# A change to a kernel

A Trainium2 kernel in Tile. Each change is traced through the code before it is run; then its result is given, and at the end why.

## The inputs

From the reference program:

~~~python
D_MODEL = 1024
BATCH = 1
SEQ = 256
DEPTH = 2
D_FF = 2816
GDN_HEADS = 8
GDN_DK = 128
GDN_DV = 128
CONV_K = 4
CHUNK = 64
MLA_HEADS = 8
Q_LORA = 384
KV_LORA = 256
QK_NOPE = 128
QK_ROPE = 64
V_HEAD = 128
ROPE_THETA = 10000.0
Q_BLOCK = 128
EPS = 1e-6
N_MOD = 9
GDN_QK = GDN_HEADS * GDN_DK
GDN_V = GDN_HEADS * GDN_DV
GDN_CONV_C = 2 * GDN_QK + GDN_V
MLA_QK = QK_NOPE + QK_ROPE
IN_SIZES = (GDN_CONV_C, GDN_V, GDN_HEADS, GDN_HEADS, Q_LORA, KV_LORA, QK_ROPE, D_MODEL, D_MODEL)
N_IN = GDN_CONV_C + GDN_V + 2 * GDN_HEADS + Q_LORA + KV_LORA + QK_ROPE + 2 * D_MODEL
DEPTH_2 = 4
N_MIXERS = 3
HEAD_DIM = 64
RMS_EPS = 1e-6
NSA_HEADS = 16
NSA_GROUPS = 4
NSA_REP = NSA_HEADS // NSA_GROUPS
NSA_KV = NSA_GROUPS * HEAD_DIM
CMP_BLOCK = 32
CMP_STRIDE = 16
CMP_HIDDEN = 256
SLC_BLOCK = 64
SLC_TOPK = 16
WINDOW = 512
WIN_QBLOCK = 128
NSA_Q_CHUNK = 64
NSA_IN = NSA_HEADS * HEAD_DIM + 6 * NSA_KV + 3 * NSA_HEADS
MOBA_HEADS = 16
MOBA_BLOCK = 256
MOBA_TOPK = 3
CONV_WIDTH = 3
def setup_inputs(seed=0):
    out = dict(first_inputs(seed))
    for name, value in second_inputs(seed + 1).items():
        if name != "x":
            out[name + "_2"] = value
    return out
def setup_inputs(seed=0):
    import zlib
    import numpy as np
    out = dict(_drawn_inputs(seed))
    spreads = {}
    factors = {'mla_q_lat_gain': 5.119,
     'mla_q_norm': 5.249,
     'mla_k_norm': 5.312,
     'norm_final_2': 2.845,
     'nsa_cmp_pos_k_2': 8.0}
    for name, (base, spread) in spreads.items():
        noise = np.random.default_rng([zlib.crc32(name.encode()), seed]).standard_normal(out[name].shape)
        drawn = base * np.exp(spread * noise) if base else spread * noise
        out[name] = __import__('jax').numpy.asarray(drawn.astype(out[name].dtype))
    for name, factor in factors.items():
        out[name] = (out[name] * factor).astype(out[name].dtype)
    return out
~~~

## The kernel

This version passes the check below. Parts that the changes do not touch are left out, as marked.

~~~python
import math
from contextlib import ExitStack
import numpy as np
import concourse.bass as bass
import concourse.tile as tile
from concourse import mybir
F32 = mybir.dt.float32
F32R = mybir.dt.float32r
I32 = mybir.dt.int32
AF = mybir.ActivationFunctionType
ALU = mybir.AluOpType
AX = mybir.AxisListType.X
PSUM = bass.MemoryType.PSUM
D = 1024
KT = D // 128
# ... lines 16 to 30 left out
class Clock:
# ... lines 32 to 59 left out
    def note(self, eng, op, a, kw):
# ... lines 61 to 63 left out
        on = out.tensor.name
# ... lines 65 to 81 left out
        acc = kw.get("accum_out")
# ... lines 83 to 112 left out
class Stream:
    def __init__(self, net):
        self.net = net
        self.units = []
# ... lines 117 to 123 left out
        self.every = 2
    def add(self, src, ku, n, proc=None, parts=128):
        u = Unit()
        u.src, u.ku, u.n, u.proc, u.parts = src, ku, n, proc, parts
        u.st = u.hi = u.lo = None
        u.split = False
# ... lines 130 to 140 left out
    def cols(self, w, c0, n, kts=KT, ku=None, whole=False):
        if ku is None:
            ku = max(1, min(kts, 1024 // n))
        out = []
        v = w.rearrange("(k p) c -> p k c", p=128)
        for k0 in range(0, kts, ku):
            m = min(ku, kts - k0)
            out.append(self.add(v[:, k0:k0 + m, c0:c0 + n], m, n, proc=keep if whole else None))
        return out
# ... lines 150 to 152 left out
        st = net.slot()
        u.st = st[:u.parts, :u.ku * u.n].rearrange("p (k n) -> p k n", n=u.n)
# ... lines 155 to 173 left out
        u.split = True
        u.st = None
# ... lines 176 to 204 left out
        self.net, self.kts = net, kts
# ... lines 206 to 214 left out
        while (t, kt) not in self.have:
# ... lines 216 to 233 left out
class Shifted:
    def __init__(self, acts, first):
        self.a, self.first = acts, first
    def wait(self, t, kt):
        self.a.wait(t, kt + self.first)
    def part(self, t, kt):
        return self.a.part(t, kt + self.first)
# ... lines 241 to 245 left out
        self.acts = Acts(net, KT)
# ... lines 247 to 290 left out
class ColNorm(Norm):
    def __init__(self, net, l, name, sh, sc):
# ... lines 293 to 300 left out
        cols = net.const([128, 3, KT])
        net.nc.vector.tensor_copy(cols, p[:, :3 * KT].rearrange("p (a k) -> p a k", a=3))
        net.nc.vector.tensor_scalar(out=cols[:, 1, :], in0=cols[:, 1, :], scalar1=1.0, scalar2=None, op0=ALU.add)
        self.cols = cols
        self.rep = net.wk()[:, :KT * 32].rearrange("p (k m) -> p k m", m=32)
        net.nc.vector.tensor_copy(self.rep, net.cond[:, :, None].to_broadcast([128, KT, 32]))
        self.units = {}
    def vec(self, t):
# ... lines 309 to 313 left out
        else:
            net.nc.scalar.activation(self.h[t], net.x[t], AF.Copy, scale=rs)
    def proc(self, u, i, kt):
# ... lines 317 to 320 left out
        ps = self.ps
        for k in range(KT):
            c = 32 * (k % 4)
            nc.tensor.matmul(ps[c:c + 32, j * 128:j * 128 + 128], lhsT=self.rep[:, k, :], rhs=u.st[:, k, :],
                             start=(k < 4), stop=(k >= KT - 4), tile_position=(0, c))
        if j == 0:
            return
        rows = net.wk()
        nc.vector.tensor_scalar(out=rows[:, :256], in0=ps[:, :256], scalar1=1.0 / 32.0, scalar2=None, op0=ALU.mult)
        ps = net.bank()
        for j in range(2):
            nc.tensor.matmul(ps[:, 2 * j:2 * j + 2], lhsT=rows[:, j * 128:j * 128 + 128], rhs=net.ones[:, :2],
                             start=True, stop=True)
        o = self.cols[:, 1:3, kt:kt + 1]
        nc.vector.tensor_tensor(out=o, in0=ps[:, :4].rearrange("p (a b) -> p a b", b=2)[:, :, 0:1], in1=o, op=ALU.add)
        o = self.cols[:, 1, kt:kt + 1]
        nc.vector.tensor_tensor(out=o, in0=o, in1=self.cols[:, 0, kt:kt + 1], op=ALU.mult)
    def k(self, kt):
        net, nc = self.net, self.net.nc
        for i in (1, 2):
            net.W.need(self.units[i, kt])
# ... lines 342 to 345 left out
        nc.vector.tensor_scalar(out=m[:, :256], in0=p[:, :256], scalar1=self.cols[:, 1, kt:kt + 1],
                                scalar2=self.cols[:, 2, kt:kt + 1], op0=ALU.mult, op1=ALU.add)
        self.acts.put(m[:, None, :256], kt, 1)
        if kt == KT - 1:
            self.h = [None, None]
class Net:
# ... lines 352 to 360 left out
        self.W = Stream(self)
# ... lines 362 to 369 left out
    def slot(self, dt=F32):
        return self.pool.tile([128, 1024], dt, tag="s", name=self._name("s"))
    def wk(self, dt=F32):
        return self.wpool.tile([128, 512], dt, tag="w", name=self._name("w"))
# ... lines 374 to 387 left out
    def bg(self, gen):
        self.bgs.append([gen, 0.0, False])
    def _advance(self, b):
# ... lines 391 to 395 left out
        if d is None:
            d = ()
        elif not isinstance(d, (tuple, list)):
# ... lines 399 to 425 left out
    def drain_bg(self, gen=None):
        while any(gen is None or b[0] is gen for b in self.bgs):
# ... lines 428 to 430 left out
        mm(ps, lhsT=xh, rhs=wh, start=first, stop=False)
        mm(ps, lhsT=xh, rhs=wl, start=False, stop=False)
        mm(ps, lhsT=xl, rhs=wh, start=False, stop=last)
    @staticmethod
    def order(n, front, tail):
        seq = [(0, i) for i in range(front)] + [(1, i) for i in range(front)]
        for i in range(front, n - tail):
            seq += [(0, i), (1, i)]
        m = max(front, n - tail)
        return seq + [(0, i) for i in range(m, n)] + [(1, i) for i in range(m, n)]
    def dense_tok(self, acts, groups, kts, front=0, tail=0, mids=None, after=None):
        seq = []
        for g, us in enumerate(groups):
            k0 = 0
            for u in us:
                seq.append((g, u, k0, u is us[-1]))
                k0 += u.ku
        ps = {}
        mids = dict(mids or {})
        for j, (t, i) in enumerate(self.order(len(seq), front, tail)):
            if j in mids:
                mids.pop(j)()
            g, u, k0, end = seq[i]
            for k in range(u.ku):
                acts.wait(t, k0 + k)
            self.W.need(u)
            if (g, t) not in ps:
                ps[g, t] = self.bank()
            for k in range(u.ku):
                kt = k0 + k
                self.mm3(ps[g, t][:, :u.n], *acts.part(t, kt), u.hi[:, k, :], u.lo[:, k, :], kt == 0, kt == kts - 1)
            u.uses += 1
            if u.uses == 2:
                self.W.done(u)
            if end and after is not None:
                after(g, t, ps.pop((g, t)))
            self.tick()
        for j in sorted(mids):
            mids[j]()
    def dense_both(self, acts, units, tail=0, mids=None, after=None):
        n = len(units)
        ps = {}
        mids = dict(mids or {})
        for j, (t, i) in enumerate(self.order(n, 0, tail)):
            if j in mids:
                mids.pop(j)()
            u = units[i]
            acts.wait(t, i)
            self.W.need(u)
            xh, xl = acts.part(t, i)
            mm = self.nc.tensor.matmul
            for g in range(2):
                if i == 0:
                    ps[g, t] = self.bank()
                c = slice(g * 512, g * 512 + 512)
                mm(ps[g, t], lhsT=xh, rhs=u.hi[:, 0, c], start=(i == 0), stop=False)
                mm(ps[g, t], lhsT=xh, rhs=u.lo[:, 0, c], start=False, stop=False)
            for g in range(2):
                c = slice(g * 512, g * 512 + 512)
                mm(ps[g, t], lhsT=xl, rhs=u.hi[:, 0, c], start=False, stop=(i == n - 1))
            u.uses += 1
            if u.uses == 2:
                self.W.done(u)
            if i == n - 1:
                for g in range(2):
                    after(g, t, ps.pop((g, t)))
            self.tick()
        for j in sorted(mids):
            mids[j]()
    def dense_by_k(self, norm, groups, after):
        G = range(len(groups))
        ps = {(g, t): self.bank() for g in G for t in range(2)}
        acts = norm.acts
        where = [(i, k) for i, u in enumerate(groups[0]) for k in range(u.ku)]
        norm.k(0)
        for kt in range(KT):
            for g in G:
                if g == self.NEXT and kt + 1 < KT:
# ... lines 509 to 512 left out
                for t in range(2):
                    self.mm3(ps[g, t][:, :u.n], *acts.part(t, kt), u.hi[:, k, :], u.lo[:, k, :], kt == 0, kt == KT - 1)
# ... lines 515 to 517 left out
        for g in G:
            for t in range(2):
                after(g, t, ps.pop((g, t)))
    def dense_feat(self, acts, u):
        for k in range(u.ku):
            for t in range(2):
                acts.wait(t, k)
        self.W.need(u)
        ps = self.bank()[:, :256]
        mm = self.nc.tensor.matmul
        for k in range(u.ku):
            xh, xl = acts.whole(k)
            wh, wl = u.hi[:, k, :], u.lo[:, k, :]
            mm(ps, lhsT=wh, rhs=xh, start=(k == 0), stop=False)
            mm(ps, lhsT=wh, rhs=xl, start=False, stop=False)
            mm(ps, lhsT=wl, rhs=xh, start=False, stop=(k == u.ku - 1))
            if k % 4 == 3 and k < u.ku - 1:
                self.tick()
        self.W.done(u)
        return ps
# ... lines 538 to 566 left out
    def load_T(self, rows, n, dst=None):
        raw = self.wk()
        self.nc.sync.dma_start(raw[:n, :128], rows)
        p = self.bank()
        self.nc.tensor.transpose(p[:, :n], raw[:n, :128], self.ident[:n, :n])
        if dst is None:
# ... lines 573 to 575 left out
    def residual(self, t, n, ps, gate, norm):
        nc = self.nc
        c = slice(n * 512, n * 512 + 512)
        x = self.x[t]
        if gate is None:
            nc.vector.tensor_tensor(out=x[:, c], in0=ps, in1=x[:, c], op=ALU.add)
        else:
            tmp = self.wk()
            nc.vector.tensor_tensor(out=tmp, in0=ps, in1=gate[:, c], op=ALU.mult)
            nc.vector.tensor_tensor(out=x[:, c], in0=tmp, in1=x[:, c], op=ALU.add)
        if norm is not None:
            norm.half(t, n)
            if n == 1:
# ... lines 589 to 606 stand in the diff
    NEXT = 0
    def ffn_units(self, w1, w3, w2, by_k=None):
        W = self.W
        if by_k is None:
            first = [W.cols(w, 0, self.FIRST) for w in (w1, w3)]
        else:
            groups = ((w1, 0), (w3, 0), (w1, self.FIRST))
            first = [[] for _ in groups]
            k0 = 0
# ... lines 616 to 623 left out
            by_k(KT)
            first.append(W.cols(w3, self.FIRST, self.FIRST))
        rest = [[W.cols(w, c, 128)[0] for w in (w1, w3)] for c in range(len(first) // 2 * self.FIRST, FF, 128)]
        dn = [W.cols(w2, n * 512, 512, kts=FKT) for n in range(2)]
        return first, rest, dn
    def ffn(self, plan, norm, gate_fn, norm_fn):
        nc = self.nc
        first, rest, dn = plan
        h = norm.acts
        gT = Acts(self, FKT)
        sg = {}
        nf = self.FIRST // 128
        def tr(j, t):
            y = sg.pop((j, t))
# ... lines 638 to 642 left out
        def after(g, t, ps):
            j = g // 2
            if g % 2 == 0:
                sg[j, t] = self.wk()
                nc.scalar.activation(sg[j, t][:, :self.FIRST], ps[:, :self.FIRST], AF.Silu)
                return
            y = sg[j, t][:, :self.FIRST]
            nc.vector.tensor_tensor(out=y, in0=ps[:, :self.FIRST], in1=y, op=ALU.mult)
            self.bg(tr(j, t))
        if isinstance(norm, ColNorm):
            self.dense_by_k(norm, first[:3], after)
            self.dense_tok(h, first[3:], KT, after=lambda g, t, ps: after(3, t, ps))
        else:
            norm.T(0)
            self.dense_tok(h, first, KT, front=6, mids={6: lambda: norm.T(1)}, after=after)
        for f, (ug, uu) in enumerate(rest):
            c = slice(f % 2 * 256, f % 2 * 256 + 256)
            if f % 2 == 0:
                y = self.wk()
            nc.scalar.activation(y[:, c], self.dense_feat(h, ug), AF.Silu)
            self.tick()
            nc.vector.tensor_tensor(out=y[:, c], in0=self.dense_feat(h, uu), in1=y[:, c], op=ALU.mult)
            if f % 2 == 1:
                gT.put(y.rearrange("p (k n) -> p k n", n=256), len(first) // 2 * nf + f - 1, 2)
# ... lines 667 to 675 stand in the diff
            if st["n"] is not None:
                st["n"].T(0)
        total = 2 * sum(len(u) for u in dn)
        self.dense_tok(gT, dn, FKT, tail=6, mids={6: prep, total - 2: early}, after=after_dn)
        return st["n"]
    def run(self):
        a, nc = self.a, self.nc
        self.setup()
        self.cond = self.load_T(a["c"].rearrange("a (k p) -> (a k) p", p=128), KT)
        self.x = [self.slot() for _ in range(2)]
        for t in range(2):
            nc.sync.dma_start(self.x[t], a["x"][0, t * 128:t * 128 + 128, :])
        nc.scalar.activation(self.cond, self.cond, AF.Silu)
        plans = []
        for kind, i in self.plan:
            plans.append(getattr(self, "plan_" + kind)(i))
            self.W.flush()
        norm = self.norm_of(0)
        for t in range(2):
            norm.half(t, 0)
            norm.half(t, 1)
            norm.vec(t)
        for s, (kind, i) in enumerate(self.plan):
            norm = getattr(self, "run_" + kind)(i, plans[s], norm, lambda s=s: self.norm_of(s + 1))
# ... lines 700 to 704 left out
    def gain_row(self, vec):
        g = self.slot()
        self.row_bcast(vec, D, g)
# ... lines 708 to 713 left out
    def run_ffn(self, i, plan, norm, norm_fn):
        return self.ffn(plan, norm, lambda: None, norm_fn)
# ... lines 716 to 719 left out
    def run_final(self, i, plan, norm, norm_fn):
        return None
    def plan_conv(self, i):
        a, W = self.a, self.W
        w = a["conv_w_in_2"][0]
        ins = []
        for j in range(KT):
            ins.append([W.cols(w, b * D + j * 128, 128)[0] for b in (1, 2, 0)])
        outs = W.cols(a["conv_w_out_2"][0], 0, D)
# ... lines 729 to 732 left out
    def run_conv(self, i, plan, norm, norm_fn):
# ... lines 734 to 737 left out
        h = norm.acts
        o = Acts(self, KT)
        cw = self.convw
        for j in range(KT):
            ps = []
            for u in ins[j]:
                ps.append(self.dense_feat(h, u))
# ... lines 745 to 749 left out
            nc.scalar.activation(y, z, AF.Copy, scale=cw[:, 16 + j:17 + j])
# ... lines 751 to 756 left out
        norm.acts = h = None
        return self.out_proj(o, outs, lambda: None, norm_fn)
    def softmax_rows(self, ps, mask, out, mx):
        self.nc.vector.tensor_tensor_reduce(out=out, in0=ps, in1=mask, scale=1.0, scalar=-3.0e38, op0=ALU.add,
                                            op1=ALU.max, accum_out=mx)
    def plan_moba(self, i):
        a, W = self.a, self.W
        w = a["moba_w_in_2"][0]
        v = [W.cols(w, 2 * D + n * 512, 512) for n in range(2)]
        qk = [[W.cols(w, b * D + j * 128, 128)[0] for b in range(2)] for j in range(KT)]
        outs = W.cols(a["moba_w_out_2"][0], 0, D)
# ... lines 768 to 770 left out
    def run_moba(self, i, plan, norm, norm_fn):
        nc = self.nc
        vu, qk, outs = plan
        h = norm.acts
        V = [self.slot() for _ in range(2)]
        def after(g, t, ps):
            nc.scalar.activation(V[t][:, g * 512:g * 512 + 512], ps, AF.Copy)
        norm.T(0)
        self.dense_tok(h, vu, KT, front=6, mids={6: lambda: norm.T(1)}, after=after)
        o = Acts(self, KT)
        self.budget["p"] = 4
        for j in range(KT):
            t = self.wk()
            for b, u in enumerate(qk[j]):
                ps = self.dense_feat(h, u)
                nc.scalar.activation(t[:, b * 256:b * 256 + 256], ps, AF.Copy)
                self.tick()
            self.bg(self.moba_pair(t, V, j, o))
        norm.acts = h = None
        self.budget["p"] = 2
        return self.out_proj(o, outs, lambda: None, norm_fn)
    def moba_pair(self, t, V, j, o):
# ... lines 793 to 796 left out
        ps = [self.bank() for _ in range(2)]
        for q0, c0, n in ((0, 0, 128), (128, 128, 256)):
            for s in range(2):
                r = slice(64 * s, 64 * s + 64)
# ... lines 801 to 803 left out
        for s in range(2):
# ... lines 805 to 809 left out
            for q, c in enumerate((slice(0, 128), slice(128, 384))):
                nc.scalar.activation(p[:, c], p[:, c], AF.Exp, bias=mx[:, 2 + q:3 + q], scale=0.125,
# ... lines 812 to 814 left out
            for q, (c, n) in enumerate(((slice(0, 128), 128), (slice(128, 384), 256))):
                nc.gpsimd.tensor_tensor(out=p[:, c], in0=p[:, c], in1=rs[:, q:q + 1].to_broadcast([128, n]),
# ... lines 817 to 841 left out
    NSA_ORDER = "v1 k0 q0 v0 q1 raw0 q2 raw1 q3 k1 c0 q4 c1 q5 q6 q7".split()
    def plan_nsa(self, i):
        a, W = self.a, self.W
        j = i // 3
        w = a["nsa_w_in_2"][j]
        P = {}
        def feat(c0, m):
            return W.cols(w, c0 + m * 128, 128)[0]
        for it in self.NSA_ORDER:
            what, n = it[:-1], int(it[-1])
            if what == "v":
                P[it] = W.cols(w, (1792, 2304)[n], (256, 304)[n])
            elif what == "k":
                P[it] = [feat(c, n) for c in (1536, 2048)]
            elif what == "q":
                P[it] = feat(0, n)
            elif what == "raw":
                P[it] = [feat((1024, 1280)[n], m) for m in range(2)]
            else:
                P[it] = W.cols(a[("nsa_cmp_k_w1_2", "nsa_cmp_v_w1_2")[n]][j], 0, 256, kts=16, whole=True)
        P["out"] = W.cols(a["nsa_w_out_2"][j], 0, D)
        return P
    def norm_nsa(self, i):
# ... lines 865 to 868 left out
        for kv, n in enumerate(("nsa_cmp_k_w2_2", "nsa_cmp_v_w2_2")):
            for dup in range(2):
                nc.sync.dma_start(
                    w2[:, kv * 256:kv * 256 + 256].rearrange("p (k m) -> p k m", m=128)[:, :, dup * 64:dup * 64 + 64],
# ... lines 873 to 875 left out
    def blocks(self, src, pos, res):
# ... lines 877 to 892 left out
        nc.vector.tensor_tensor(out=f3, in0=f3, in1=pos[:, :, None].to_broadcast([128, 16, 60]), op=ALU.add)
        res["b"] = f3
    def compress(self, blk, units):
# ... lines 896 to 898 left out
        ps = self.bank()
        k0 = 0
        for u in units:
# ... lines 902 to 915 left out
    def gelu_T(self, w, res):
# ... lines 917 to 921 left out
        nc.scalar.activation(y, y, AF.Tanh, scale=math.sqrt(2.0 / math.pi))
# ... lines 923 to 929 left out
        nc.scalar.activation(hT[:, :120], p[:, :120], AF.Copy, scale=0.5)
        res["h"] = hT[:, :120].rearrange("p (k m) -> p k m", m=60)
    def cmp_keys(self, w, cw2, C):
# ... lines 933 to 936 left out
        ps = self.bank()
# ... lines 938 to 942 left out
        for s in range(2):
            r = slice(64 * s, 64 * s + 64)
# ... lines 945 to 957 left out
        ps = self.bank()
# ... lines 959 to 965 left out
    def run_nsa(self, i, P, norm, norm_fn):
        nc = self.nc
        h = norm.acts
# ... lines 969 to 971 left out
        KH, KL = ([self.slot(F32R).rearrange("p (g b n) -> p g b n", g=2, b=2) for _ in range(2)] for _ in range(2))
        o = Acts(self, KT)
        Q = [self.slot().rearrange("p (j n) -> p j n", n=256) for _ in range(2)]
        O = [self.slot().rearrange("p (j n) -> p j n", n=256) for _ in range(2)]
# ... lines 976 to 978 left out
        self.W.pool = self.NSA_POOL
        def values(n, u, **kw):
            def after(g, t, ps):
                nc.scalar.activation(V[:, n, t, :], ps[:, :256], AF.Copy)
                if n == 1:
                    nc.scalar.activation(gates[:, t, :], ps[:, 256:304], AF.Tanh, scale=0.5)
            self.dense_tok(h, [u], KT, after=after, **kw)
        def keys(m, us):
            for b, u in enumerate(us):
                ps = self.dense_feat(h, u)
                for gh in range(2):
                    r, r2 = slice(64 * gh, 64 * gh + 64), slice(64 - 64 * gh, 128 - 64 * gh)
# ... lines 991 to 996 left out
        def query(j, u):
            ps = self.dense_feat(h, u)
# ... lines 999 to 1001 left out
            self.bg(self.nsa_pair(q, KH[j // 4][:, gh], KL[j // 4][:, gh], V, gates, j, O[j // 4][:, j % 4, :], C))
            C["q"].add(j)
            self.tick()
        def raw(n, us):
            r = self.wk().rearrange("p (m n) -> p m n", m=2)
            for m, u in enumerate(us):
                ps = self.dense_feat(h, u)
                nc.scalar.activation(r[:, m, :], ps, AF.Copy)
                self.tick()
            self.bg(self.blocks(r, pos[n], blk[n]))
        def compress(n, us):
            w = self.compress(blk[n], us)
            self.bg(self.cmp_values(w, cw2, C) if n else self.cmp_keys(w, cw2, C))
            C["n"] = C.get("n", 0) + 1
            if C["n"] == 2:
                for g in range(4):
                    self.bg(self.nsa_cmp(g, Q, gates, C, O, o))
        norm.T(0)
        for i, it in enumerate(self.NSA_ORDER):
            n = int(it[-1])
            if i == 0:
                front = len(P[it])
                values(n, P[it], front=front, mids={front: lambda: norm.T(1)})
# ... lines 1025 to 1027 left out
            else:
                {"v": values, "k": keys, "q": query, "raw": raw, "c": compress}[it[:-1]](n, P[it])
        norm.acts = h = None
        self.budget["p"] = 2
        norm = self.out_proj(o, P["out"], lambda: None, norm_fn)
        self.W.pool = 0
        return norm
    def stack(self, q):
        nc = self.nc
        st = self.wk(F32R).rearrange("p (s n) -> p s n", s=2)
        for s in range(2):
            r, r2 = slice(64 * s, 64 * s + 64), slice(64 - 64 * s, 128 - 64 * s)
# ... lines 1040 to 1043 left out
    def nsa_pair(self, q, KH, KL, V, gates, j, O, C):
# ... lines 1045 to 1049 left out
        st = self.stack(q)
        yield st, KH, KL
        prob = [self.slot() for _ in range(2)]
        P1 = [p[:, 0:512].rearrange("p (b n) -> p b n", b=2) for p in prob]
        P0 = [p[:, 512:768].rearrange("p (b n) -> p b n", b=2) for p in prob]
        for t in (1, 0):
            yield from self.take(2)
            ps = [self.bank() for _ in range(2)]
# ... lines 1058 to 1063 left out
            mx, nb, sm = (self.sm([128, 2, 2]) for _ in range(3))
# ... lines 1065 to 1070 left out
            for s in range(2):
                p = (P0, P1)[t][s]
                for b in range(2):
                    nc.scalar.activation(p[:, b, :], p[:, b, :], AF.Exp, bias=nb[:, b, s:s + 1], scale=0.125,
# ... lines 1075 to 1078 left out
            for s in range(2):
# ... lines 1080 to 1084 left out
                else:
                    nc.gpsimd.tensor_tensor(out=p, in0=p, in1=sm[:, :, s:s + 1].to_broadcast([128, 2, n]), op=ALU.mult)
# ... lines 1087 to 1113 left out
    def nsa_cmp(self, g, Q, gates, C, O, o):
# ... lines 1115 to 1138 left out
        nc.vector.tensor_tensor(out=x, in0=bv[:, :, :, :n], in1=self.cmp_mask[:, :, None, :].to_broadcast(full),
# ... lines 1140 to 1143 left out
        nc.vector.tensor_tensor(out=x, in0=x, in1=mx[:, :, :, None].to_broadcast(full), op=ALU.subtract)
        nc.scalar.activation(x, x, AF.Exp, scale=0.125)
# ... lines 1146 to 1150 left out
        nc.vector.tensor_tensor(out=x, in0=x, in1=sm[:, :, :, None].to_broadcast(full), op=ALU.mult)
# ... lines 1152 to 1161 left out
        bs = [self.bank() for _ in range(2)]
        for r in range(4):
            rr = slice(32 * r, 32 * r + 32)
# ... lines 1165 to 1170 left out
    def ada(self, l, p, now=False):
        if (l, p) not in self.ada_p:
            st = {"left": KT}
            w = self.a["ada_w"][l]
            def proc(u, kt, st=st):
                nc = self.nc
                if kt == 0:
                    st["acc"] = acc = self.slot()
                    nc.gpsimd.memset(acc, 0.0)
# ... lines 1180 to 1187 stand in the diff
                    st["units"].append(self.W.add(
                        w[kt * 128:kt * 128 + 128, p * D:p * D + D].rearrange("p (k n) -> p k n", k=1), 1, D,
                        proc=lambda u, kt=kt: proc(u, kt)))
                if now:
                    make()
                else:
                    self.W.queue.append(make)
            self.ada_p[l, p] = st
        return self.ada_p[l, p]
    def ada_rows(self, l, p, fn):
        st = self.ada_p[l, p]
        for u in st["units"]:
            self.W.need(u)
        acc = st.pop("acc")
        hi, lo = self.slot(F32R), self.slot(F32R)
        for n in range(2):
            c = slice(n * 512, n * 512 + 512)
            self.nc.scalar.activation(hi[:, c], acc[:, c], AF.Copy)
            self.nc.vector.tensor_sub(lo[:, c], acc[:, c], hi[:, c])
        for n in range(2):
            c = slice(n * 512, n * 512 + 512)
# ... lines 1209 to 1212 left out
    def ada_gate(self, l, p):
        g = self.slot()
        def fn(n, ps):
            self.nc.scalar.activation(g[:, n * 512:n * 512 + 512], ps, AF.Copy, scale=0.5, bias=0.5)
        self.ada_rows(l, p, fn)
        return g
    def ada_norm(self, l, name, sh, sc):
        g = self.gain_row(self.a[name][l])
        b = self.slot()
        def fg(n, ps):
            c = slice(n * 512, n * 512 + 512)
            self.nc.vector.scalar_tensor_tensor(out=g[:, c], in0=ps, scalar=1.0, in1=g[:, c], op0=ALU.add,
                                                op1=ALU.mult)
        def fb(n, ps):
            self.nc.scalar.activation(b[:, n * 512:n * 512 + 512], ps, AF.Copy)
        self.ada_rows(l, sc, fg)
        self.ada_rows(l, sh, fb)
        return Norm(self, g, b)
    def plan_ffn1(self, l):
        a = self.a
        W = self.W
# ... lines 1234 to 1240 stand in the diff
            v = a["ada_w"][l].rearrange("(k p) c -> p k c", p=128)
            def by_k(kt):
                if kt == KT:
                    queue()
                    return
                for i, p in ((1, 1), (2, 0)):
                    c = p * D + kt * 128
                    self.col_units[i, kt] = W.add(v[:, :, c:c + 128], KT, 128,
                                                  proc=lambda u, i=i, kt=kt: self.col_norm.proc(u, i, kt))
# ... lines 1250 to 1254 left out
    def norm_ffn1(self, l):
# ... lines 1256 to 1258 left out
        self.col_norm.units = self.col_units
        return self.col_norm
    def run_ffn1(self, l, plan, norm, norm_fn):
        return self.ffn(plan, norm, lambda: self.ada_gate(l, 2), norm_fn)
    def plan_ffn2(self, l):
# ... lines 1264 to 1270 left out
        self.W.every = 2
# ... lines 1272 to 1274 left out
    def run_ffn2(self, l, plan, norm, norm_fn):
        return self.ffn(plan, norm, lambda: self.ada_gate(l, 8), norm_fn)
    cc = None
    def setup_mix(self):
# ... lines 1279 to 1326 left out
        for shift, dst in ((0.25, self.cc), (0.0, self.sn)):
            nc.vector.tensor_scalar(out=k, in0=ang, scalar1=1.0 / (2 * math.pi), scalar2=shift, op0=ALU.mult,
                                    op1=ALU.add)
            nc.vector.tensor_scalar(out=k, in0=k, scalar1=magic, scalar2=None, op0=ALU.add)
            nc.vector.tensor_scalar(out=k, in0=k, scalar1=-magic, scalar2=None, op0=ALU.add)
            for i, c in enumerate((c1, c2, c3)):
                nc.vector.scalar_tensor_tensor(out=r, in0=k, scalar=-c, in1=(r if i else ang), op0=ALU.mult,
                                               op1=ALU.add)
            nc.vector.tensor_scalar(out=r, in0=r, scalar1=shift * 2 * math.pi, scalar2=lim, op0=ALU.add, op1=ALU.min)
# ... lines 1336 to 1362 stand in the diff
        return P
    def norm_mix(self, l):
        a, nc = self.a, self.nc
        if self.cc is None:
            self.setup_mix()
        self.gconv = self.load_T(a["gdn_conv"][l].rearrange("j (k p) -> (j k) p", p=128), 96, self.wk()[:, :96])
        rows = self.slot()
        o = 0
        self.rows = {}
        for nm, n in (("mla_q_lat_gain", 384), ("mla_kv_lat_gain", 256), ("mla_q_norm", 192), ("mla_k_norm", 192)):
            self.rows[nm] = rows[:, o:o + n]
            self.row_bcast(a[nm][l], n, self.rows[nm])
            o += n
        r2 = self.wk()
        for nm, o, n in (("gdn_out_gain", 0, 128), ("gdn_a_log", 128, 8), ("gdn_dt_bias", 136, 8)):
            self.rows[nm] = r2[:, o:o + n]
            self.row_bcast(a[nm][l], n, self.rows[nm])
        gain = self.rows["gdn_out_gain"]
        nc.vector.tensor_scalar(out=gain, in0=gain, scalar1=0.5, scalar2=None, op0=ALU.mult)
        return self.ada_norm(l, "norm_mix", 3, 4)
    def run_mix(self, l, P, norm, norm_fn):
        nc = self.nc
        self.W.ring = 7
        self.W.pool = 0
        h = norm.acts
        lat = [self.slot() for _ in range(2)]
        def after_lat(g, t, ps):
            nc.scalar.activation(lat[t][:, g * 360:g * 360 + 360], ps[:, :360], AF.Copy)
        norm.T(0)
        self.dense_tok(h, P["lat"], KT, front=8, mids={8: lambda: norm.T(1)}, after=after_lat)
        G = {"z": [self.slot() for _ in range(2)]}
        latT = Acts(self, 5)
        kpe = self.wk()
        self.bg(self.gdn_pre(l, lat, G))
# ... lines 1397 to 1421 stand in the diff
                    for s in range(1, 4):
                        tap = (3 - s) * 24 + ft
                        nc.vector.scalar_tensor_tensor(out=y[:, s:], in0=ps[:, :256 - s], scalar=cw[:, tap:tap + 1],
# ... lines 1425 to 1455 stand in the diff
            c = slice(g * 512, g * 512 + 512)
            nc.vector.scalar_tensor_tensor(out=y[t][:, c], in0=sg["ga"][t][:, c], scalar=1.0, in1=ps, op0=ALU.add,
                                           op1=ALU.mult)
        self.dense_both(oa, P["wa"], after=after_a)
        yT = Acts(self, KT)
        def after_b(g, t, ps):
            c = slice(g * 512, g * 512 + 512)
            tmp = self.wk()
            nc.vector.scalar_tensor_tensor(out=tmp, in0=sg["gb"][t][:, c], scalar=1.0, in1=ps, op0=ALU.add,
                                           op1=ALU.mult)
            nc.vector.tensor_tensor(out=y[t][:, c], in0=tmp, in1=y[t][:, c], op=ALU.add)
            def tr():
                yield y[t]
                p = self.bank()
                for k in range(4):
                    kk = g * 4 + k
# ... lines 1472 to 1481 stand in the diff
        w = self.wk()
        beta, x, e, s, s2, acc, g = (w[:, i * 16:i * 16 + 16].rearrange("p (t h) -> p t h", t=2) for i in range(7))
        A = w[:, 112:120]
        gc = w[:, 128:160].rearrange("p (k h) -> p k h", k=4)
        nc.scalar.activation(A, self.rows["gdn_a_log"], AF.Exp)
        for t in range(2):
            nc.scalar.activation(beta[:, t, :], lat[t][:, 0:8], AF.Tanh, scale=0.5)
            nc.vector.tensor_tensor(out=x[:, t, :], in0=lat[t][:, 8:16], in1=self.rows["gdn_dt_bias"], op=ALU.add)
        nc.vector.tensor_scalar(out=beta, in0=beta, scalar1=0.5, scalar2=0.5, op0=ALU.mult, op1=ALU.add)
        nc.vector.scalar_tensor_tensor(out=s, in0=x, scalar=-1.0, in1=x, op0=ALU.mult, op1=ALU.max)
        nc.scalar.activation(e, s, AF.Exp, scale=-1.0)
# ... lines 1493 to 1496 left out
        nc.vector.tensor_scalar(out=acc, in0=s2, scalar1=2.0 / 17.0, scalar2=None, op0=ALU.mult)
        for k in (15, 13, 11, 9, 7, 5, 3):
            nc.vector.scalar_tensor_tensor(out=acc, in0=acc, scalar=2.0 / k, in1=s2, op0=ALU.add, op1=ALU.mult)
        nc.vector.scalar_tensor_tensor(out=acc, in0=acc, scalar=2.0, in1=s, op0=ALU.add, op1=ALU.mult)
        nc.vector.scalar_tensor_tensor(out=acc, in0=x, scalar=0.0, in1=acc, op0=ALU.max, op1=ALU.add)
        nc.vector.scalar_tensor_tensor(out=g, in0=acc, scalar=-1.0, in1=A[:, None, :].to_broadcast([128, 2, 8]),
                                       op0=ALU.mult, op1=ALU.mult)
        Gm = [self.slot().rearrange("p (h n) -> p h n", n=128) for _ in range(2)]
        for t in range(2):
            nc.vector.tensor_tensor(out=Gm[t], in0=self.upto[:, None, :].to_broadcast([128, 8, 128]),
                                    in1=g[:, t, :, None].to_broadcast([128, 8, 128]), op=ALU.mult)
        yield Gm
        ps = self.bank()
        mm(ps[:, 0:16], lhsT=self.upto, rhs=g.rearrange("p t h -> p (t h)"), start=True, stop=True)
        mm(ps[:, 16:24], lhsT=self.after_, rhs=g[:, 0, :], start=True, stop=True)
        nc.scalar.activation(gc[:, 0:2, :], ps[:, 0:16].rearrange("p (k h) -> p k h", k=2), AF.Copy, scale=-1.0)
        nc.scalar.activation(gc[:, 2, :], ps[:, 16:24], AF.Copy)
        E0 = [self.slot().rearrange("p (h k n) -> p h k n", h=4, k=2) for _ in range(2)]
# ... lines 1515 to 1518 left out
        for t in range(2):
            for hb in range(2):
                R = self.bank()
                Rv = R.rearrange("p (h n) -> p h n", n=128)
                mm(R, lhsT=self.ones, rhs=Gm[t][:, hb * 4:hb * 4 + 4, :].rearrange("p h n -> p (h n)"), start=True,
                   stop=True)
                m = self.wk().rearrange("p (h n) -> p h n", n=128)
                nc.vector.tensor_tensor(out=m, in0=Rv, in1=self.lower_neg[:, None, :].to_broadcast([128, 4, 128]),
# ... lines 1527 to 1531 left out
        for hb in range(2):
            for k in range(4):
                hh = hb * 4 + k
                nc.scalar.activation(E0[hb][:, k, 0, :], ms[hb][:, k, :], AF.Exp, bias=gc[:, 0, hh:hh + 1])
                nc.scalar.activation(E0[hb][:, k, 1, :], Rs[2 + hb][:, k, :], AF.Exp, bias=gc[:, 2, hh:hh + 1])
                nc.scalar.activation(E1[:, hh, :], ms[2 + hb][:, k, :], AF.Exp, bias=gc[:, 1, hh:hh + 1])
        self.give(2)
        G["beta"], G["E0"], G["E1"] = beta, E0, E1
    def gdn_batch(self, hb, f, G, oa):
# ... lines 1541 to 1543 left out
        while "E1" not in G:
            yield ()
        hs = slice(hb * 4, hb * 4 + 4)
        beta = G["beta"]
        def per_head(v):
            return v[:, :, None].to_broadcast([128, 4, 128])
# ... lines 1550 to 1573 left out
        E0, E1 = G["E0"][hb], G["E1"][:, hs, :]
        nc.gpsimd.tensor_tensor(out=E0, in0=E0, in1=C[:, 0, :, None, None].to_broadcast([128, 4, 2, 128]),
# ... lines 1576 to 1588 left out
        for rhs, dst, k1 in ((kf, N0, 0), (qf, Q0, 1)):
            for z in range(2):
                b = self.bank()
                for k in range(2):
                    hh = 2 * z + k
                    mm(b[:, k * 256:k * 256 + 256], lhsT=kf[:, hh, 0:128], rhs=rhs[:, hh, :], start=True, stop=True)
# ... lines 1595 to 1601 left out
        G["E0"][hb] = E0 = E1 = None
# ... lines 1603 to 1605 left out
        for b in range(4):
            r = slice(32 * b, 32 * b + 32)
# ... lines 1608 to 1612 left out
        nc.vector.tensor_tensor(out=X, in0=nv, in1=self.lv[:, 0, None, :].to_broadcast([128, 8, 32]), op=ALU.mult)
        nc.vector.scalar_tensor_tensor(out=Pm, in0=X, scalar=-1.0,
                                       in1=self.id32[:, None, :].to_broadcast([128, 8, 32]), op0=ALU.mult,
                                       op1=ALU.add)
        nc.vector.transpose(out=XP[:, 0:256], in_=XP[:, 256:512])
        for s in range(4):
            eng = nc.vector if s == 0 else nc.gpsimd
            eng.tensor_tensor(out=NL[:, s], in0=nv, in1=self.lv[:, s + 1, None, :].to_broadcast([128, 8, 32]),
# ... lines 1621 to 1623 left out
        for s in range(4):
            yield XP, NL
            b = self.bank()
            for m in range(8):
                for k in range(4):
                    r = slice(32 * k, 32 * k + 32)
# ... lines 1630 to 1634 left out
            for m in range(8):
                for k in range(4):
                    r = slice(32 * k, 32 * k + 32)
# ... lines 1638 to 1643 left out
        for b in range(4):
            r = slice(32 * b, 32 * b + 32)
            nc.gpsimd.tensor_copy(PF[r, :, r], Pm[r])
        def off(m, rows, cols):
            return N0[rows, m, cols] if m < 4 else N1[rows, 0, m - 4, cols]
        b = self.bank()
        Y = self.wk()
        for m in range(8):
            for c in range(2):
                r, r2 = slice(64 * c, 64 * c + 32), slice(64 * c + 32, 64 * c + 64)
# ... lines 1654 to 1658 left out
        for c in range(2):
            r2 = slice(64 * c + 32, 64 * c + 64)
# ... lines 1661 to 1664 left out
        for m in range(8):
            y = slice(m * 32, m * 32 + 32)
            for c in range(2):
                r, r2 = slice(64 * c, 64 * c + 32), slice(64 * c + 32, 64 * c + 64)
                mm(b[r, y], lhsT=Y[r2, y], rhs=Pm[r2, m, :], start=True, stop=True, tile_position=(64 * c + 32, 64 * c))
            mm(b[32:64, y], lhsT=Pm[32:64, m, :], rhs=Y[32:64, y], start=True, stop=True)
        for c in range(2):
            r, r2 = slice(64 * c, 64 * c + 32), slice(64 * c + 32, 64 * c + 64)
            nc.scalar.activation(PF[r, :, r2], b[r, :256].rearrange("p (m n) -> p m n", n=32), AF.Copy, scale=-1.0)
        nc.scalar.activation(xv[32:64, :, 0:32], b[32:64, :256].rearrange("p (m n) -> p m n", n=32), AF.Copy,
                             scale=-1.0)
# ... lines 1676 to 1678 left out
        top, bot = slice(0, 64), slice(64, 128)
# ... lines 1680 to 1689 left out
        nc.scalar.activation(PF[top, :, bot], b[top, :].rearrange("p (m n) -> p m n", n=64), AF.Copy, scale=-1.0)
# ... lines 1691 to 1704 left out
        po = [self.bank() for _ in range(2)]
# ... lines 1706 to 1713 left out
        for k in range(4):
            c = slice(k * 128, k * 128 + 128)
# ... lines 1716 to 1720 left out
        for t in range(2):
# ... lines 1722 to 1725 left out
            nc.scalar.activation(w, o, AF.Square, scale=128.0 ** -0.5)
# ... lines 1727 to 1735 left out
        for t in range(2):
            z = G["z"][t][:, hb * 512:hb * 512 + 512]
# ... lines 1738 to 1740 left out
        for t in range(2):
# ... lines 1742 to 1744 left out
            oa.put(h4(b), hb * 4, 4, t)
    def rope(self, out, x, t, nh, eng):
# ... lines 1747 to 1749 left out
        eng.tensor_tensor(out=b[:, :, 0:32], in0=x[:, :, 32:64], in1=self.sn[:, t, None, 0:32].to_broadcast(bc),
                          op=ALU.mult)
        eng.tensor_tensor(out=b[:, :, 32:64], in0=x[:, :, 0:32], in1=self.sn[:, t, None, 32:64].to_broadcast(bc),
                          op=ALU.mult)
        eng.tensor_tensor(out=out, in0=x, in1=self.cc[:, t, None, :].to_broadcast([128, nh, 64]), op=ALU.mult)
        eng.tensor_tensor(out=out, in0=out, in1=b, op=ALU.add)
    def mla_pre(self, l, lat, latT, kpe, G):
# ... lines 1757 to 1760 left out
        for t in range(2):
            ss = self.sm([128, 2])
            junk = self.wk()
            nc.scalar.activation(junk[:, :384], lat[t][:, 16:400], AF.Square, scale=384.0 ** -0.5,
                                 accum_out=ss[:, 0:1])
            nc.scalar.activation(junk[:, :256], lat[t][:, 400:656], AF.Square, scale=1.0 / 16.0,
# ... lines 1767 to 1926 left out
~~~

## The check

Each version is built for the chip and then run in the instruction-level simulator with its race detector on. The run must end, and the outputs must be finite and agree with the reference within bounds. A version can fail by a data race, a semaphore race, a deadlock, NaN or inf, wrong values, a read of memory that it has not written, or a refusal by the build. The simulator fills memory that was never written with NaN and refuses most reads of bytes that still belong to an earlier tile. Tile gives a tile its slot at its first write; tiles of one tag take their slots in the order in which the code first writes them, while other ready work may be reordered; a deadlock over slots is found when the kernel is built.

## Change 1, to the kernel above

~~~diff
--- before.py
+++ after.py
@@ -589,18 +589,24 @@
                 norm.vec(t)
         else:
             nc.sync.dma_start(self.out[t * 128:t * 128 + 128, c], x[:, c])
-    def out_proj(self, acts, units, gate_fn, norm_fn, tail=4, lead=2):
-        st = {}
+    @staticmethod
+    def preparer(st, gate_fn, norm_fn):
         def prep():
             st["n"] = norm_fn()
             st["g"] = gate_fn()
+        return prep
+    def out_proj(self, acts, units, gate_fn, norm_fn, tail=4, lead=2, st=None):
+        prep = None
+        if st is None:
+            st = {}
+            prep = self.preparer(st, gate_fn, norm_fn)
         def after(g, t, ps):
             self.residual(t, g, ps, st["g"], st["n"])
         def early():
             if st["n"] is not None:
                 st["n"].T(0)
         n = 2 * len(units)
-        self.dense_both(acts, units, tail, mids={1: prep, n - tail + lead: early}, after=after)
+        self.dense_both(acts, units, tail, mids={1: prep, n - tail + lead: early} if prep else {n - tail + lead: early}, after=after)
         return st["n"]
     FIRST = 512
     FIRST_KU = (1,) * KT
@@ -667,9 +673,7 @@
             self.tick()
         norm.acts = h = None
         st = {}
-        def prep():
-            st["n"] = norm_fn()
-            st["g"] = gate_fn()
+        prep = self.preparer(st, gate_fn, norm_fn)
         def after_dn(g, t, ps):
             self.residual(t, g, ps, st["g"], st["n"])
         def early():
@@ -1180,8 +1184,17 @@
                     b = self.a["ada_b"][l:l + 1, p * D:p * D + D]
                     nc.gpsimd.dma_start(acc[0:1, :], b)
                 acc = st["acc"]
-                nc.vector.scalar_tensor_tensor(out=acc, in0=u.st[:, 0, :], scalar=self.cond[:, kt:kt + 1], in1=acc,
-                                               op0=ALU.mult, op1=ALU.add)
+                x, c = u.st[:, 0, :], self.cond[:, kt:kt + 1]
+                if self.ADA_POOL == 0:
+                    nc.vector.scalar_tensor_tensor(out=acc, in0=x, scalar=c, in1=acc, op0=ALU.mult, op1=ALU.add)
+                    return
+                if self.ADA_POOL == 1:
+                    nc.scalar.activation(x, x, AF.Copy, scale=c)
+                elif self.ADA_POOL == 2:
+                    nc.gpsimd.tensor_scalar(out=x, in0=x, scalar1=c, scalar2=None, op0=ALU.mult)
+                else:
+                    nc.gpsimd.tensor_tensor(out=x, in0=x, in1=c.to_broadcast([128, D]), op=ALU.mult)
+                nc.gpsimd.tensor_tensor(out=acc, in0=acc, in1=x, op=ALU.add)
             st["units"] = []
             for kt in range(KT):
                 def make(kt=kt):
@@ -1234,7 +1247,7 @@
         W.every = 2
         by_k = None
         def queue():
-            for p in (2, 4, 3):
+            for p in self.ADA1:
                 self.ada(l, p)
         if self.plan[0] == ("ffn1", l):
             self.col_units = {}
@@ -1336,27 +1349,32 @@
             nc.vector.tensor_scalar(out=r, in0=r, scalar1=-lim, scalar2=None, op0=ALU.max)
             nc.scalar.activation(dst[:, :, 32:64], r.rearrange("p (t n) -> p t n", t=2), AF.Sin)
             nc.scalar.activation(dst[:, :, 0:32], dst[:, :, 32:64], AF.Copy, scale=(1.0 if shift else -1.0))
-    MIX_ORDER = (("ga", 0), ("up", 0), ("ga", 1), ("up", 1), ("gb", 0), ("up", 2), ("gb", 1), ("up", 3))
+    PREP = 4
+    ADA1 = (2, 4, 3)
+    EVERY = 3
+    ADA_POOL = 3
+    MIX_ORDER = "z0 z1 qkv0 qkv1 ga0 up0 ga1 up1 gb0 up2 gb1 up3".split()
     def plan_mix(self, l):
         a, W = self.a, self.W
         self.ada(l, 4, True)
         self.ada(l, 3, True)
         for p in (5, 7, 6):
             self.ada(l, p)
-        W.every = 4
+        W.every = self.EVERY
         w = a["w_in"][l]
         P = {}
         P["lat"] = [W.cols(w, 4096, 360), W.cols(w, 4456, 360)]
         def qkv(h):
             return [W.cols(w, b * D + h * 128, 128)[0] for b in range(3)]
-        P["z"] = [W.cols(w, 3072 + n * 512, 512) for n in range(2)]
-        P["qkv"] = [qkv(h) for h in range(8)]
-        for what, n in self.MIX_ORDER:
-            if what == "up":
-                P[what, n] = (W.cols(a["mla_w_q_up"][l], n * 384, 384, kts=3),
-                              W.cols(a["mla_w_kv_up"][l], n * 512, 512, kts=2))
+        for it in self.MIX_ORDER:
+            what, n = it[:-1], int(it[-1])
+            if what == "qkv":
+                P[it] = [qkv(h) for h in range(n * 4, n * 4 + 4)]
+            elif what == "up":
+                P[it] = (W.cols(a["mla_w_q_up"][l], n * 384, 384, kts=3),
+                         W.cols(a["mla_w_kv_up"][l], n * 512, 512, kts=2))
             else:
-                P[what, n] = W.cols(w, (4816 if what == "ga" else 5840) + n * 512, 512)
+                P[it] = W.cols(w, {"z": 3072, "ga": 4816, "gb": 5840}[what] + n * 512, 512)
         P["wa"] = W.cols(a["w_branch_a"][l], 0, D)
         P["wb"] = W.cols(a["w_branch_b"][l], 0, D)
         P["out"] = W.cols(a["w_out"][l], 0, D)
@@ -1397,25 +1415,26 @@
         pre = self.mla_pre(l, lat, latT, kpe, G)
         self.bg(pre)
         lat = None
-        def after_z(g, t, ps):
-            c = slice(g * 512, g * 512 + 512)
-            zt = G["z"][t][:, c]
-            th = self.wk()
-            nc.scalar.activation(th, ps, AF.Tanh, scale=0.5)
-            nc.vector.scalar_tensor_tensor(out=zt, in0=th, scalar=1.0, in1=ps, op0=ALU.add, op1=ALU.mult)
-            z3 = zt.rearrange("p (h n) -> p h n", n=128)
-            gr = self.rows["gdn_out_gain"][:, None, :].to_broadcast([128, 4, 128])
-            nc.gpsimd.tensor_tensor(out=z3, in0=z3, in1=gr, op=ALU.mult)
-        self.dense_tok(h, P["z"], KT, after=after_z)
         oa = Acts(self, KT)
         ob = Acts(self, KT)
         cw = self.gconv
-        for hb in range(2):
+        kv = Shifted(latT, 3)
+        sg = {}
+        def z(n, us):
+            def after(g, t, ps):
+                zt = G["z"][t][:, n * 512:n * 512 + 512]
+                th = self.wk()
+                nc.scalar.activation(th, ps, AF.Tanh, scale=0.5)
+                nc.vector.scalar_tensor_tensor(out=zt, in0=th, scalar=1.0, in1=ps, op0=ALU.add, op1=ALU.mult)
+                z3 = zt.rearrange("p (h n) -> p h n", n=128)
+                gr = self.rows["gdn_out_gain"][:, None, :].to_broadcast([128, 4, 128])
+                nc.gpsimd.tensor_tensor(out=z3, in0=z3, in1=gr, op=ALU.mult)
+            self.dense_tok(h, [us], KT, after=after)
+        def qkv(hb, us):
             f = [self.slot().rearrange("p (h n) -> p h n", n=256) for _ in range(3)]
             for hh in range(4):
                 for b in range(3):
-                    u = P["qkv"][hb * 4 + hh][b]
-                    ps = self.dense_feat(h, u)
+                    ps = self.dense_feat(h, us[hh][b])
                     ft = b * 8 + hb * 4 + hh
                     y = f[b][:, hh, :]
                     nc.scalar.activation(y, ps, AF.Copy, scale=cw[:, 72 + ft:73 + ft])
@@ -1425,31 +1444,27 @@
                                                        in1=y[:, s:], op0=ALU.mult, op1=ALU.add)
                     nc.scalar.activation(y, y, AF.Silu)
                     self.tick()
-            gen = self.gdn_batch(hb, f, G, oa)
-            self.bg(gen)
-            f = None
-        sg = {}
-        def gate(nm, n):
-            if nm not in sg:
-                sg[nm] = [self.slot() for _ in range(2)]
-            def after(g, t, ps):
-                nc.scalar.activation(sg[nm][t][:, n * 512:n * 512 + 512], ps, AF.Tanh, scale=0.5)
-            self.dense_tok(h, [P[nm, n]], KT, after=after)
-        kv = Shifted(latT, 3)
-        def up(c):
+            self.bg(self.gdn_batch(hb, f, G, oa))
+        def gate(nm):
+            def run(n, us):
+                if nm not in sg:
+                    sg[nm] = [self.slot() for _ in range(2)]
+                def after(g, t, ps):
+                    nc.scalar.activation(sg[nm][t][:, n * 512:n * 512 + 512], ps, AF.Tanh, scale=0.5)
+                self.dense_tok(h, [us], KT, after=after)
+            return run
+        def up(c, us):
             hp = {}
             def after_q(g, t, ps):
                 self.mla_q(hp, t, ps)
             def after_kv(g, t, ps):
                 self.mla_kv(hp, t, ps, kpe, G)
-            self.dense_tok(latT, [P["up", c][0]], 3, after=after_q)
-            self.dense_tok(kv, [P["up", c][1]], 2, after=after_kv)
+            self.dense_tok(latT, [us[0]], 3, after=after_q)
+            self.dense_tok(kv, [us[1]], 2, after=after_kv)
             self.bg(self.mla_pair(c, hp, ob))
-        for what, n in self.MIX_ORDER:
-            if what == "up":
-                up(n)
-            else:
-                gate(what, n)
+        does = {"z": z, "qkv": qkv, "ga": gate("ga"), "gb": gate("gb"), "up": up}
+        for it in self.MIX_ORDER:
+            does[it[:-1]](int(it[-1]), P[it])
         norm.acts = h = latT = kv = None
         y = [self.slot() for _ in range(2)]
         def after_a(g, t, ps):
@@ -1472,10 +1487,13 @@
                     nc.tensor.transpose(p[:, k * 128:k * 128 + 128], y[t][:, kk * 128:kk * 128 + 128], self.ident)
                 yT.put(p.rearrange("p (k n) -> p k n", n=128), g * 4, 4, t)
             self.bg(tr())
-        self.dense_both(ob, P["wb"], tail=3, after=after_b)
+        st = {}
+        gate_fn = lambda: self.ada_gate(l, 5)
+        prep = self.preparer(st, gate_fn, norm_fn)
+        self.dense_both(ob, P["wb"], tail=3, mids={self.PREP: prep}, after=after_b)
         self.W.ring = 8
         self.W.pool = 0
-        return self.out_proj(yT, P["out"], lambda: self.ada_gate(l, 5), norm_fn)
+        return self.out_proj(yT, P["out"], gate_fn, norm_fn, st=st)
     def gdn_pre(self, l, lat, G):
         nc = self.nc
         mm = nc.tensor.matmul
~~~

### Trace

1. Hunks in diff order.
   - `preparer` becomes a static method. `out_proj` accepts a ready `st` and then omits mid 1.
   - `ffn` uses `preparer`.
   - `proc` in `ada` (tag "s": stage slot `u.st`, slot `acc`) takes the `ADA_POOL == 3` branch, two GpSimd multiplies/adds over [128, 1024].
   - `plan_ffn1` loops over `self.ADA1`.
   - `plan_mix` has `W.every` 4 → 3, and string keys.
   - `run_mix` turns the z, qkv, gate and up code into a dispatch over `MIX_ORDER`.
   - The tail of `run_mix` runs `prep` at step 4 of the `wb` product. It touches slots for the gain, shift, gate, hi and lo, plus PSUM banks.

2. `preparer(st, gate_fn, norm_fn)` returns a closure that writes `st["n"]`, then `st["g"]`. In `ffn` the dict is the same `st` that `after_dn` and `early` read. For `out_proj` without `st`, `prep` is made and the mids are `{1: prep, n - tail + lead: early}`, as before. A plain truth test on a function object picks this branch correctly. These two hunks change no emitted instruction.

3. Does `out_proj` with `st` read a missing key? In `run_mix`, `mids={self.PREP: prep}` is consumed inside `dense_both(ob, ...)`. `wb` has ku = max(1, min(8, 1)) = 1, so 8 units and 16 steps. Step 4 exists, and `mids.pop(4)()` runs before the call returns. `out_proj` then uses the filled `st`, and `early` at 16 - 4 + 2 = 14 finds `st["n"]`. Both keys are written before the first `residual`.

4. Operands of the ADA branch. `x = u.st[:, 0, :]` is [128, 1024] F32 in a tag "s" slot, and `c = self.cond[:, kt:kt + 1]` is [128, 1]. The multiply is `nc.gpsimd.tensor_tensor(out=x, in0=x, in1=c.to_broadcast([128, D]), op=ALU.mult)`. All operands are SBUF: `x` is loaded by DMA into a `slot()`, and `cond` is the output of an in-place Silu activation that `load_T` filled. GpSimd's ban on PSUM in the Trainium skill's PSUM page therefore is not met. A broadcast [128, 1] input to a GpSimd `tensor_tensor` also stands in `moba_pair`. Output and input coincide element for element.

5. Could the in-place write spoil a later reader of the stage? `add` gives each kt its own unit, and the `proc` lambda binds `kt=kt`. The only uses of an ada unit's data in printed code are inside `proc`; `ada_rows` afterwards reads `acc`. Trips: kt = 0 sets `acc` by memset and row 0 by `nc.gpsimd.dma_start(acc[0:1, :], b)`, then adds x·cond0. kt = 3 adds x·cond3, and kt = 7 adds the last. The sum is the old one up to rounding. Multiply after load, add after multiply, and add after the bias DMA are recorded as dependences on these tiles. The GPSIMD page warns that consecutive Pool instructions are no barrier between cores. Here every lane reads its own partition, and dependencies on tiles receive generated semaphores besides.

6. Does the multiply write `x` while `acc` readers run? They are different tiles. The next kt's load goes to another slot or waits for the release after the `acc` add, because that add is an accessor. This closes.

7. `ADA1 = (2, 4, 3)` equals the old tuple. `plan_mix` calls `self.ada(l, 4, True)` afterwards, which is a no-op where the key exists; nothing changes.

8. Plan order. Old: lat, z0, z1, eight heads of qkv, then ga0 up0 ga1 up1 gb0 up2 gb1 up3. New: `"z0 z1 qkv0 qkv1 ga0 up0 ga1 up1 gb0 up2 gb1 up3"`, where qkv0 makes heads 0..3 and qkv1 heads 4..7. The offsets are z 3072 + n·512, ga 4816 and gb 5840, so the stream order is equal. `it[:-1]` for "qkv1" is "qkv", index 1.

9. Run order against the plan order. `z(0)` then `z(1)` each call `dense_tok(h, [us], KT)`. The old call had groups z0 and z1 in one sequence of 8 units with front = tail = 0, interleaving t per unit. The split gives the same steps, with `after` at each group's end and columns `n * 512`. `qkv(1, us)` uses `us[hh][b]` and `ft = b * 8 + 4 + hh`, as before. `gate("ga")` makes two tiles on its first call only. `up` receives `us[0]` (3 kts) and `us[1]` (2 kts), with `kv = Shifted(latT, 3)` made earlier on the same `latT`. Old `G["z"]` columns all get written, and `f` becomes a local handed to `gdn_batch`. `h`, `latT` and `kv` are cleared only after the loop, through the shared cells.

10. Do the new closures keep tiles alive longer? `does` holds `z`, `qkv`, `up` and two `run` functions. They refer to cells for `h`, `latT` and `kv`, which become None, and to `sg`, `G`, `oa` and `ob`, which the frame already held. No extra tile reference results.

11. Where do the queued ada units land? Unit counts: lat 4 + 4 (ku 2), z 8, qkv 24, gates 16, ups 4·(2 + 1) = 12. That is 68; wa brings 76, wb 84 and out 92. The queue holds 3·8 = 24 units for p = 5, 7, 6. If one is placed per three ordinary units, the 24th lies near unit 72, inside wa. At `every` 4 it would have needed 96, past `out`. The lines of `add` that place them are left out, but any placement at this rate precedes wb.

12. So can `self.W.need(u)` in `ada_rows` force later loads at wb step 4? `order(8, 0, 3)` gives (0,0) (1,0) (0,1) (1,1) (0,2), so step 4 is t = 0, i = 2. The units for 7, 6 and 5 lie ahead of wb unit 0 in the stream, so they need no wb or out slot. `EVERY` and `PREP` fit together.

13. PSUM at step 4. `dense_both` holds (g, t) for 2·2 = 4 banks. The old prep at step 1 met 2 banks. `ada_rows` evacuates through `fn(n, ps)`; its bank lines 1209 to 1212 are left out. Even two banks there would make 6 of 8, leaving 2 for the background. `ffn`'s prep already runs with four banks open: `dn` has two groups, and at its step 6 one group with both t, so 2. That comparison is weaker; the budget lines are left out, and no printed count exceeds 8.

14. Slots at prep. New live together: gain, shift and gate (3), transient hi and lo (2), beside `y` (2), `sg["gb"]` (2), `ob`, the ring and later `yT`. At this point `h`, `latT`, `f`, E0 and the batch's tiles are past use, so far more slots have come free than the 3 held longer. The pool size is left out, so the total cannot be formed. The earlier `acc` for p = 6 (near unit 48 instead of 64) costs one slot in the gate and up phase; that is the thinnest place.

15. Would the early tiles wait on later work? The gain, shift and gate are read in `out_proj`'s `residual`, after `yT` is written. `yT`'s slots can come from `oa` and the `ga` gate tiles, whose last readers come earlier in program order. No printed cycle appears.

16. Ring: prep now runs with `self.W.ring = 7` rather than 8. By step 12 its units are already in the stream, so ring width does not decide it.

17. Weighing: the riskiest new access is the early `ada_rows` at wb step 4. It closes on `W.every = self.EVERY` putting all 24 units before wb. The remaining doubt is a slot deadlock from the earlier `acc` and norm tiles, possible but not shown by any printed line. The forecast is that the version passes.

Verdict before the run: it passes the check (chance of passing: 75 in 100).

### Result

The version passed the check.

## Why change 1 passed

A near version was refused by the build:

~~~text
ValueError: I-753: Engine Pool is invalid for TensorScalarPtr instruction. Must be DVE. A scalar_tensor_tensor runs only on the Vector engine (DVE), and the compiler refuses the program. Use nc.vector.scalar_tensor_tensor
  line 161, in _split: u.proc(u)
  line 1194, in <lambda>: proc=lambda u, kt=kt: proc(u, kt)))
  line 1187, in proc: (nc.gpsimd if self.ADA_POOL and kt % self.ADA_POOL == 0 else nc.vector).scalar_tensor_tensor(
  line 97, in call: r = f(*a, **kw)
~~~

From that version to this one:

~~~diff
--- before.py
+++ after.py
@@ -1185,6 +1185,15 @@
                     nc.gpsimd.dma_start(acc[0:1, :], b)
                 acc = st["acc"]
-                (nc.gpsimd if self.ADA_POOL and kt % self.ADA_POOL == 0 else nc.vector).scalar_tensor_tensor(
-                    out=acc, in0=u.st[:, 0, :], scalar=self.cond[:, kt:kt + 1], in1=acc, op0=ALU.mult, op1=ALU.add)
+                x, c = u.st[:, 0, :], self.cond[:, kt:kt + 1]
+                if self.ADA_POOL == 0:
+                    nc.vector.scalar_tensor_tensor(out=acc, in0=x, scalar=c, in1=acc, op0=ALU.mult, op1=ALU.add)
+                    return
+                if self.ADA_POOL == 1:
+                    nc.scalar.activation(x, x, AF.Copy, scale=c)
+                elif self.ADA_POOL == 2:
+                    nc.gpsimd.tensor_scalar(out=x, in0=x, scalar1=c, scalar2=None, op0=ALU.mult)
+                else:
+                    nc.gpsimd.tensor_tensor(out=x, in0=x, in1=c.to_broadcast([128, D]), op=ALU.mult)
+                nc.gpsimd.tensor_tensor(out=acc, in0=acc, in1=x, op=ALU.add)
             st["units"] = []
             for kt in range(KT):
@@ -1344,5 +1353,5 @@
     ADA1 = (2, 4, 3)
     EVERY = 3
-    ADA_POOL = 1
+    ADA_POOL = 3
     MIX_ORDER = "z0 z1 qkv0 qkv1 ga0 up0 ga1 up1 gb0 up2 gb1 up3".split()
     def plan_mix(self, l):
~~~

The version holds where the ada product leaves the Vector engine. With `ADA_POOL = 3`, `proc` skips the `self.ADA_POOL == 0`, 1 and 2 arms and issues two plain elementwise instructions: `nc.gpsimd.tensor_tensor(out=x, in0=x, in1=c.to_broadcast([128, D]), op=ALU.mult)`, then `nc.gpsimd.tensor_tensor(out=acc, in0=acc, in1=x, op=ALU.add)`. The only `scalar_tensor_tensor` left in `proc` is written `nc.vector` and stands under `== 0`.

The near version set `ADA_POOL = 1`. Since `kt % 1 == 0` for every kt, all of its multiply-adds went to `nc.gpsimd`. The build refused at `proc`: "Engine Pool is invalid for TensorScalarPtr instruction. Must be DVE". The deciding rule comes from that message. The skill pages show an elementwise `TENSOR_TENSOR` on GPSIMD.

Overwriting `x` is sound: each kt has its own unit, and printed code uses that unit's data only in `proc`; `ada_rows` reads `acc`. Both instructions start at the same partition, so each Q7 core meets only its own rows, and Tile orders the bias DMA into `acc[0:1, :]` before the add.

The early `prep` holds too: step 4 of the `wb` product fills `st` before `out_proj` reads it. The arms for 1 and 2 are not run.

On a chip. No chip run of this version is shown, and a pass in the simulator leaves that open.

The trace in hindsight. Steps 4 to 6 close the engine risk: SBUF operands, `tensor_tensor`, the in-place write. None asks whether the old `scalar_tensor_tensor` could run on Pool, and step 17 ranks the early `ada_rows` as riskiest instead.

Step 13 is false in "already runs with four banks open": at step 6 of 44 only group 0 is open for both t, so 2, as its own sentence ends. Step 14 is false in "near unit 48 instead of 64": p = 6 starts with the 17th queued unit, so by step 11's rate near 51 instead of 68. The accumulators for 5 and 7 also move, from about 4 to 3 and 36 to 27.

Steps 11 to 16 rested partly on left-out queue, pool and budget lines; the pass settles their deadlock doubts for this build.

To carry over. When a fused multiply-add is moved from the Vector engine to GpSimd, check that the builder admits that instruction on Pool. `scalar_tensor_tensor` is refused there, while here two `tensor_tensor` instructions with a broadcast operand build, and overwriting the stage is sound provided nothing reads it afterwards.
